# A change to a kernel

A Trainium2 kernel in raw Bass. Each change is traced through the code before it is run; then its result is given, and at the end why.

## The inputs

From the reference program:

~~~python
D_MODEL = 1024
BATCH = 1
SEQ = 256
DEPTH = 2
DEC_BATCH = 1
DEC_SEQ = 256
PAST_LEN = 128
GRID_W = 64
D_FF = 2816
N_EVEN = (DEPTH + 1) // 2
N_ODD = DEPTH // 2
EPS = 1e-6
POOL_WIDTH = D_MODEL // 2
POOL_GROUPS = 4
POOL_GROUP_W = POOL_WIDTH // POOL_GROUPS
POOL_WINDOWS = (2, 4, 8, 16)
HYENA_WIDTH = D_MODEL // 2
HYENA_BANDS = 16
HYENA_EMB = 1 + 2 * HYENA_BANDS
HYENA_FILTER_HIDDEN = 64
HYENA_SHORT = 3
HYENA_MOD_SHIFT = 0.05
HYENA_DECAY_TARGET = 1e-2
HYENA_FAST_DECAY_PCT = 0.3
HYENA_SLOW_DECAY_PCT = 1.5
AB_IN = POOL_WIDTH + 3 * HYENA_WIDTH
AB_OUT = POOL_WIDTH + HYENA_WIDTH
N_HEADS = 16
HEAD_DIM = D_MODEL // N_HEADS
NA_MAX_ROWS = 8
NA_COLS = 16
kernel_name = "hybrid_pool_hyena_natten_encoder"
~~~

The reference program's inputs, by name, type and shape:

~~~text
x_prompt: float32 [1, 256, 1024]
x_sample: float32 [1, 256, 1024]
norm_g: float32 [2, 3, 1024]
ffn_w_gate: float32 [2, 2, 1024, 2816]
ffn_w_up: float32 [2, 2, 1024, 2816]
ffn_w_down: float32 [2, 2, 2816, 1024]
w_in_ab: float32 [1, 1024, 2048]
pool_w: float32 [1, 4, 128, 128]
pool_scale: float32 [1, 512]
short_w: float32 [1, 3, 1536]
short_b: float32 [1, 1536]
filt_w1: float32 [1, 33, 64]
filt_b1: float32 [1, 64]
filt_w2: float32 [1, 64, 64]
filt_b2: float32 [1, 64]
filt_w3: float32 [1, 64, 64]
filt_b3: float32 [1, 64]
filt_freq: float32 [1, 64]
filt_w_out: float32 [1, 64, 1024]
filt_deltas: float32 [1, 1024]
hyena_bias: float32 [1, 512]
w_out_ab: float32 [1, 1024, 1024]
w_qkv: float32 [1, 1024, 3072]
q_norm_g: float32 [1, 64]
k_norm_g: float32 [1, 64]
rpb: float32 [1, 16, 15, 31]
w_o: float32 [1, 1024, 1024]
~~~

## The kernel

This version passes the check below. Parts that the changes do not touch are left out, as marked.

~~~python
from contextlib import ExitStack
import numpy as np
import concourse.bass as bass
from concourse import mybir
F32 = mybir.dt.float32
F32R = mybir.dt.float32r
ACT = mybir.ActivationFunctionType
ALU = mybir.AluOpType
AX = mybir.AxisListType
P = 128
D = 1024
KD = D // P
FF = 2816
KF = FF // P
SEQ = 256
NSEQ = 2
TOK = NSEQ * SEQ
TT = TOK // P
EPS = 1e-6
HEADS = 16
HD = 64
PAIRS = HEADS // 2
GRID_W = 64
ROWS = SEQ // GRID_W
RPB_R, RPB_C = 15, 31
DR = 2 * ROWS - 1
NA_COLS = 16
WINDOWS = (2, 4, 8, 16)
HW = 512
KH = HW // P
EMB, HID = 33, 64
NFREQ = SEQ
PAD = 8
PROW = SEQ + 2 * PAD
MAGIC = 1.5 * 2.0 ** 23
TWO_PI = 2.0 * np.pi
PI_A = 6.28125
PI_B = float(np.float32(np.round((TWO_PI - PI_A) * 2.0 ** 21) / 2.0 ** 21))
PI_C = float(np.float32(TWO_PI - PI_A - PI_B))
SIN_MAX = 3.1415925
C_ID, C_HEAD, C_MEAN, C_EPS, C_T, C_MASK, C_ALL = 0, 128, 130, 131, 132, 134, 198
V_NORM, V_PSCALE, V_SW, V_SB, V_GQ, V_GK, V_B1, V_FREQ, V_ALL = 0, 48, 52, 88, 100, 101, 102, 105, 106
UNIT_CREDIT, EVAC_CREDIT, LOW_CREDIT = 2, 2, 3
SCORE_CREDIT, TURN_CREDIT, VALUE_CREDIT, OUT_CREDIT, COPY_CREDIT, STORE_CREDIT = 4, 2, 2, 1, 1, 16
class Phase:
    def __init__(self, name, iters, slots, ktiles, groups_at):
        self.name, self.iters, self.slots, self.kt, self.groups_at = name, iters, slots, ktiles, groups_at
        self.per = slots
        self.gper = len(groups_at)
    def unit(self, i, j):
        return self.unit0 + self.per * i + j
    def group(self, i, j):
        return self.group0 + self.gper * i + self.groups_at.index(j)
def plan():
    up = lambda n: Phase(f"up{n}", KF // 2, 4, KD, [0, 1, 2, 3])
    down = lambda n: Phase(f"down{n}", KD // 2, 4, KF // 2, [1, 3])
    phases = [up(0), down(0), Phase("w_in", KH, 4, KD, [0, 1, 2, 3]), Phase("w_out", 2, 4, KD, [0, 1, 2, 3]),
              up(1), down(1), up(2), down(2), Phase("qkv", PAIRS, 3, KD, [0, 1, 2]),
              Phase("w_o", 2, 4, KD, [0, 1, 2, 3]), up(3), down(3)]
    unit, group, uses = 0, KD, [0] * 4
    for n, ph in enumerate(phases):
        ph.unit0, ph.group0, ph.uses0 = unit, group, list(uses)
        unit += ph.iters * ph.per
        group += ph.iters * ph.gper
        for s in range(ph.slots):
            uses[s] += ph.iters
        ph.next = phases[n + 1] if n + 1 < len(phases) else None
    return phases
def build_trunk(nc, a, y_prompt, y_sample):
    phases = plan()
    by = {ph.name: ph for ph in phases}
    NEXT_NORM = {"down0": 1, "w_out": 2, "down1": 3, "down2": 4, "w_o": 5}
    NEXT_NORM["down1"] = 3
    NORM_OF = {"up0": 0, "w_in": 1, "up1": 2, "up2": 3, "qkv": 4, "up3": 5}
# ... lines 75 to 80 left out
    w_qkv = a["w_qkv"].rearrange("o (k p) f -> (o p) k f", p=P)
    w_o = a["w_o"].rearrange("o (k p) f -> (o p) k f", p=P)
    bias_dram = nc.dram_tensor("bias_by_column", [GRID_W, HEADS, DR * GRID_W], F32).ap()
    with ExitStack() as ctx:
        def sb(name, shape, dt=F32, where=ctx):
            return where.enter_context(nc.sbuf_tensor(name, shape, dt))
        def sem(name):
            return ctx.enter_context(nc.semaphore(name))
# ... lines 89 to 109 left out
        def region(rows):
            own = ExitStack()
            got = [sb(*r, where=own) for r in rows]
            own.close()
            return got
# ... lines 115 to 146 left out
        bank = [ctx.enter_context(nc.psum_tensor(f"bank{b}", [P, TOK], F32)) for b in range(8)]
# ... lines 148 to 150 left out
        mix_in, toep_in, braw_in = sem("mix_in"), sem("toep_in"), sem("braw_in")
        high, low, unit_done, evac = sem("high"), sem("low"), sem("unit_done"), sem("evac")
        xh_done, xl_done, sq_done, acc_done = sem("xh_done"), sem("xl_done"), sem("sq_done"), sem("acc_done")
        mean_mm, std_done, rwide_done, rbc_mm, rbc_done = (sem("mean_mm"), sem("std_done"), sem("rwide_done"),
# ... lines 155 to 171 left out
        rqk_done = sem("rqk_done")
        kb_mm, kn_done, v_mm, vs_done = sem("kb_mm"), sem("kn_done"), sem("v_mm"), sem("vs_done")
        qh_done, ql_done, kh_done, kl_done = sem("qh_done"), sem("ql_done"), sem("kh_done"), sem("kl_done")
        mask_done, gqk_done, y_ready, y_mm, y_copied = (sem("mask_done"), sem("gqk_done"), sem("y_ready"), sem("y_mm"),
# ... lines 176 to 178 left out
        def settle(eng):
            eng.wait_ge(low, LOW_CREDIT)
        def unit_bank(ph, j):
            if ph.name == "qkv":
                return (0, 1, 0)[j]
            return j // 2 if ph.name.startswith("down") else j
        def unit_source(ph, i, j):
            if ph.name.startswith("up"):
                return (wu if j % 2 else wg)[ffn_of[ph.name], :, :, bass.ds((2 * i + j // 2) * P, P)]
            if ph.name.startswith("down"):
                return wd[ffn_of[ph.name], :, (j % 2) * (KF // 2):(j % 2 + 1) * (KF // 2),
                          bass.ds((2 * i + j // 2) * P, P)]
            if ph.name == "w_in":
                return w_in[:, :, bass.ds((3 - j) * HW + i * P, P)]
            if ph.name == "qkv":
                return w_qkv[:, :, bass.ds(j * D + i * P, P)]
            return (w_out if ph.name == "w_out" else w_o)[:, :, bass.ds((4 * i + j) * P, P)]
        @block.sync
        def _(sp):
# ... lines 198 to 202 left out
            def load(ph, i):
                for j in range(ph.per):
                    sp.wait_ge(low, ph.unit(i, j) - 2 + LOW_CREDIT)
                    sp.dma_start(raw[j][:, 0:ph.kt, :], unit_source(ph, i, j)).then_inc(raw_in[j], 16)
            for ph in phases:
# ... lines 208 to 210 left out
                else:
                    with sp.Fori(0, ph.iters) as i:
                        load(ph, i)
        def early(ph, i, j):
            return ph.name == "w_o" and isinstance(i, int) and i == 0 and j == 2
        def split_place(ph, i, j):
            return (j if ph.name == "qkv" or early(ph, i, j) else j % 2), j
        def ahead(ph, i, j, last):
            if j + 2 < ph.per:
                return ph, i, j + 2
            if last:
                return (ph.next, 0, j + 2 - ph.per) if ph.next else (None, 0, 0)
            return ph, i + 1, j + 2 - ph.per
        def split_high(act, ph, i, j):
            if ph is None:
                return
            w, r = split_place(ph, i, j)
            act.wait_ge(raw_in[r], 16 * (ph.uses0[r] + 1 + i))
            back = 2 if early(ph, i, j) else 1
            act.wait_ge(unit_done, ph.unit(i, j) - back + UNIT_CREDIT)
            act.activation(wh[w][:, 0:ph.kt, :], raw[r][:, 0:ph.kt, :], ACT.Copy).then_inc(high, 1)
        def split_low(dve, ph, i, j):
            if ph is None:
                return
            w, r = split_place(ph, i, j)
            dve.wait_ge(high, ph.unit(i, j) + 1)
            dve.tensor_tensor(wl[w][:, 0:ph.kt, :], raw[r][:, 0:ph.kt, :], wh[w][:, 0:ph.kt, :].bitcast(F32),
                              ALU.subtract).then_inc(low, 1)
        def chunk_base(norm):
            return KD * norm
        def out_chunk(ph, i, j):
            return 2 * i + j // 2 if ph.name.startswith("down") else 4 * i + j
        def phase_loop(eng, ph, body, after_first=None, first=0):
            if after_first or ph.name in NORM_OF or ph.name == "w_o":
                body(0, False)
                if after_first:
                    after_first()
                first = 1
            if ph.iters - 1 > first:
                with eng.Fori(first, ph.iters - 1) as i:
                    body(i, False)
            body(ph.iters - 1, True)
        @block.scalar
        def _(act):
            col = lambda n: vec[:, bass.ds(n, 1)]
            act.dma_start(cst[:, :], a["c_small"]).then_inc(const_in, 16)
            act.dma_start(vrow[:, :], a["v_params"]).then_inc(vec_in, 16)
# ... lines 258 to 261 left out
            def residual(ph, i, j, norm):
                d = out_chunk(ph, i, j)
                act.wait_ge(evac, ph.group(i, j) + 1 + EVAC_CREDIT)
                settle(act)
                residual_parts(norm, d, j // 2 % 2 if ph.name.startswith("down") else j % 2)
            def residual_parts(norm, d, parity):
                act.activation(xh[:, bass.ds(d, 1), :], x[:, bass.ds(d, 1), :], ACT.Copy,
                               scale=col(V_NORM + norm * KD + d)).then_inc(xh_done, 1)
                act.activation(sqtmp[:, parity, :], x[:, bass.ds(d, 1), :], ACT.Square).then_inc(sq_done, 1)
            def norm_std(norm):
                act.wait_ge(mean_mm, norm + 1)
                act.activation(rcol[:, :], bank[7][:, 0:TT], ACT.Sqrt, bias=cst[:, C_EPS:C_EPS + 1]).then_inc(std_done, 1)
            def evacuate(ph, i, j):
                if ph.name.startswith("up"):
                    f = 2 * i + j // 2
                    g, u = ga[j // 2], ua[j // 2]
                    if j % 2 == 0:
                        act.wait_ge(evac, ph.group(i, j) + 1 + EVAC_CREDIT)
                        act.activation(g[:, :], g[:, :], ACT.Silu).then_inc(silu_done, 1)
                    else:
# ... lines 282 to 298 left out
                elif ph.name == "w_in":
                    if j < 3:
                        at = (2 - j) * KH + i
                        dst = x0[:, bass.ds(i, 1), :] if j == 2 else ua[j][:, :]
                        act.wait_ge(evac, ph.group(i, j) + 1 + EVAC_CREDIT)
                        settle(act)
                        act.activation(dst, ga[j % 2][:, :], ACT.Identity, bias=col(V_SB + at),
# ... lines 306 to 311 left out
            for d in range(KD):
                act.wait_ge(evac, d + 1 + EVAC_CREDIT)
                if d >= 2:
                    act.wait_ge(acc_done, d - 1)
# ... lines 316 to 319 left out
            for r in range(DR):
                src = bass.AP(a["rpb"].tensor, (RPB_R // 2 - ROWS + 1 + r) * RPB_C + RPB_C // 2,
                              [[RPB_R * RPB_C, HEADS], [-1, GRID_W], [1, GRID_W]])
                act.dma_start(bias_dram[:, :, r * GRID_W:(r + 1) * GRID_W].rearrange("q h c -> h q c"), src)\
                   .then_inc(toep_in, 16)
            def attention(p, projects, attends, last):
                ph = by["qkv"]
                if projects:
                    if attends:
# ... lines 329 to 335 left out
                    split_high(act, *ahead(ph, p, 0, last))
                    if not attends:
                        norm_std(NORM_OF["qkv"])
                    act.wait_ge(evac, ph.group(p, 0) + 1 + EVAC_CREDIT)
                    act.activation(sqq[:, :], qt[:, :], ACT.Square).then_inc(sqq_done, 1)
                def exps(h):
                    n = 4 * (p - 1) + h
                    act.wait_ge(mx_done, n + 1)
                    for t in range(2):
                        act.activation(sc[:, h, t, :], sc[:, h, t, :], ACT.Exp, bias=nmax[:, h % 2, t:t + 1],
                                       accum_out=rsum[:, h % 2, t:t + 1]).then_inc(exp_done, 1)
                def probs_t(h):
                    n = 4 * (p - 1) + h
                    act.wait_ge(t_mm, n + 1)
                    act.wait_ge(pv_mm, n - 1 + VALUE_CREDIT)
                    act.activation(pt[:, h % 2, :, :], bank[2 if h % 2 else 6][:, :].rearrange("p (k q) -> p k q", k=2), ACT.Copy)\
                       .then_inc(t_done, 1)
# ... lines 353 to 355 left out
                if projects:
                    split_high(act, *ahead(ph, p, 1, last))
                    act.wait_ge(evac, ph.group(p, 1) + 1 + EVAC_CREDIT)
                    act.activation(sqk[:, :], kt[:, :], ACT.Square).then_inc(sqk_done, 1)
                if attends and projects:
                    probs_t(0)
                    probs_t(1)
                    exps(2)
                    exps(3)
                elif attends:
# ... lines 366 to 368 left out
                    probs_t(1)
                    split_high(act, by["w_o"], 0, 2)
                if projects:
                    act.wait_ge(ms_mm, p + 1)
# ... lines 373 to 376 left out
                    act.activation(qh[:, :], qt[:, :], ACT.Copy).then_inc(qh_done, 1)
                    act.wait_ge(kn_done, p + 1)
                    act.activation(kh[:, :], kt[:, :], ACT.Copy).then_inc(kh_done, 1)
                    split_high(act, *ahead(ph, p, 2, last))
# ... lines 381 to 393 left out
            def main_body(ph):
                def body(i, last):
                    for j in range(ph.per):
                        if last and ph.next:
                            evacuate(ph, i, j)
                        if not early(ph, i, j + 2):
                            split_high(act, *ahead(ph, i, j, last))
                        if ph.name in NORM_OF and isinstance(i, int) and i == 0 and j == 0:
                            norm_std(NORM_OF[ph.name])
                        if not last or not ph.next:
                            evacuate(ph, i, j)
                return body
            for ph in phases:
# ... lines 407 to 415 left out
                if ph.name == "down0":
                    for j in range(4):
                        split_high(act, *ahead(ph, 0, j, False))
                        evacuate(ph, 0, j)
                        if j < 3:
# ... lines 421 to 423 left out
                    continue
                if ph.name == "qkv":
                    attention(0, True, False, False)
                    with act.Fori(1, PAIRS - 1) as p:
                        attention(p, True, True, False)
                    attention(PAIRS - 1, True, True, True)
                    attention(PAIRS, False, True, False)
                    continue
                def decays():
                    act.wait_ge(mix_in, 16 * 7)
                    act.activation(absd[:, :], absd[:, :], ACT.Abs).then_inc(dec_done, 1)
                    act.wait_ge(dec_done, 1)
                    for t in range(2):
                        act.activation(decay[:, t, :, :].rearrange("p a c -> p (a c)"), absd[:, :], ACT.Exp,
                                       scale=cst[:, C_T + t:C_T + t + 1]).then_inc(dec_done, 1)
# ... lines 439 to 453 left out
        def _(dve):
            col = lambda n, rows=P: vec[0:rows, bass.ds(n, 1)]
            dve.memset(sqacc[:, :], 0.0).then_inc(low, LOW_CREDIT)
            for n, (s, credit) in enumerate(((unit_done, UNIT_CREDIT), (evac, EVAC_CREDIT), (s_used, SCORE_CREDIT),
                                             (t_done, TURN_CREDIT), (pv_mm, VALUE_CREDIT), (ol_done, OUT_CREDIT),
                                             (y_copied, COPY_CREDIT), (y_out[0], STORE_CREDIT), (y_out[1], STORE_CREDIT))):
# ... lines 460 to 485 left out
            def part_low(norm, d):
                dve.wait_ge(xh_done, chunk_base(norm) + d + 1)
                dve.scalar_tensor_tensor(out=xl[:, bass.ds(d, 1), :], in0=x[:, bass.ds(d, 1), :],
                                         scalar=col(V_NORM + norm * KD + d), in1=xh[:, bass.ds(d, 1), :].bitcast(F32),
                                         op0=ALU.mult, op1=ALU.subtract).then_inc(xl_done, 1)
            def residual_low(norm, d, parity):
                part_low(norm, d)
                dve.wait_ge(sq_done, chunk_base(norm) + d + 1)
                dve.wait_ge(acc_done, chunk_base(norm) + d)
                dve.tensor_tensor(sqacc[:, :], sqacc[:, :], sqtmp[:, parity, :], ALU.add).then_inc(acc_done, 1)
            def norm_factor(norm):
                dve.wait_ge(std_done, norm + 1)
                dve.reciprocal(rcol[:, :], rcol[:, :]).then_inc(rwide_done, 1)
                dve.wait_ge(rwide_done, 2 * norm + 1)
                dve.tensor_copy(rwide[:, :, :], rcol[:, :].unsqueeze(2).to_broadcast([P, TT, P])).then_inc(rwide_done, 1)
                dve.wait_ge(rbc_mm, norm + 1)
                dve.tensor_copy(rbc[:, :], bank[7][:, :]).then_inc(rbc_done, 1)
                dve.memset(sqacc[:, :], 0.0).then_inc(rbc_done, 1)
                dve.wait_ge(rbc_done, 2 * norm + 2)
            def scaled(ph, i, j, out, b, shape=None):
                dve.wait_ge(unit_done, ph.unit(i, j) + 1 + UNIT_CREDIT)
                src, r = bank[b][:, :], rbc[:, :]
                if shape:
                    src, r = src.rearrange(shape, s=NSEQ), r.rearrange(shape, s=NSEQ)
                dve.tensor_tensor(out, src, r, ALU.mult).then_inc(evac, 1)
            def evacuate(ph, i, j):
                if ph.name.startswith("up"):
# ... lines 513 to 515 left out
                    if j % 2:
                        dve.wait_ge(silu_done, n + f + 1)
                        dve.wait_ge(evac, ph.group(i, j) + 1 + EVAC_CREDIT)
                        dve.tensor_tensor(u[:, :], g[:, :], u[:, :], ALU.mult).then_inc(h_done, 1)
                        dve.wait_ge(hh_done, n + f + 1)
                        dve.tensor_tensor(hl[:, bass.ds(f, 1), :], u[:, :], hh[:, bass.ds(f, 1), :].bitcast(F32),
                                          ALU.subtract).then_inc(hl_done, 1)
                elif ph.name == "w_in":
# ... lines 524 to 528 left out
                    src = ga[j % 2]
                    if not isinstance(n, int) or n > 0:
                        dve.wait_ge(tap_done, 2 * n)
                    scaled(ph, i, j, src[:, :], j)
# ... lines 533 to 546 left out
                elif j in ph.groups_at:
# ... lines 548 to 550 left out
                    b = unit_bank(ph, j)
                    dve.wait_ge(unit_done, ph.unit(i, j) + 1 + UNIT_CREDIT)
                    out = ga[parity][:, :] if ph.name == "down3" else x[:, bass.ds(d, 1), :]
                    dve.scalar_tensor_tensor(out=out, in0=bank[b][:, :], scalar=factor, in1=x[:, bass.ds(d, 1), :],
                                             op0=ALU.mult, op1=ALU.add).then_inc(evac, 1)
                    if ph.name != "down3":
                        residual_low(NEXT_NORM[ph.name], d, parity)
            for d in range(KD):
                dve.wait_ge(x_mm, d + 1)
                dve.tensor_copy(x[:, d, :], bank[d][:, :]).then_inc(evac, 1)
            split_low(dve, phases[0], 0, 0)
            for d in range(KD):
                part_low(0, d)
            split_low(dve, phases[0], 0, 1)
            def attention(p, projects, attends, last):
                ph = by["qkv"]
                def maxima(h):
                    s, a_ = h // 2, h % 2
                    n = 4 * (p - 1) + h
                    dve.wait_ge(s_mm, n + 1)
                    for t in range(2):
                        dve.scalar_tensor_tensor(out=sc[:, h, t, :], in0=bank[4 + h % 2][:, t * SEQ:(t + 1) * SEQ],
                                                 scalar=rqk[:, 0, 2 * s + t, a_:a_ + 1],
                                                 in1=bmask[:, a_, (2 - 2 * t) * GRID_W:(6 - 2 * t) * GRID_W],
                                                 op0=ALU.mult, op1=ALU.add).then_inc(s_used, 1)
                    dve.wait_ge(s_used, 2 * (n + 1) + SCORE_CREDIT)
                    dve.tensor_reduce(nmax[:, h % 2, :], sc[:, h, :, :], AX.X, ALU.max, negate=True)\
                       .then_inc(mx_done, 1)
                def normalise(h):
                    n = 4 * (p - 1) + h
                    dve.wait_ge(exp_done, 2 * n + 2)
                    dve.reciprocal(rsum[:, h % 2, :], rsum[:, h % 2, :]).then_inc(rs_done, 1)
                    dve.wait_ge(rs_done, n + 1)
                    for t in range(2):
                        dve.tensor_scalar(sc[:, h, t, :], sc[:, h, t, :], rsum[:, h % 2, t:t + 1], None,
                                          ALU.mult).then_inc(p_done, 1)
                if projects:
# ... lines 588 to 590 left out
                    split_low(dve, *ahead(ph, p, 0, last))
                    if not attends:
                        norm_factor(NORM_OF["qkv"])
                        scaled(ph, p, 0, qt[:, :], 0)
                if attends:
# ... lines 596 to 605 left out
                if attends:
# ... lines 607 to 609 left out
                    normalise(3)
                    if not projects:
                        split_low(dve, by["w_o"], 0, 2)
                if projects:
                    dve.wait_ge(ms_std, p + 1)
# ... lines 615 to 619 left out
                    dve.scalar_tensor_tensor(out=kt[:, :], in0=kt[:, :], scalar=gqk[:, 0:1], in1=bank[3][:, :],
                                             op0=ALU.mult, op1=ALU.mult).then_inc(kn_done, 1)
                    if attends:
                        dve.wait_ge(v_mm, p)
# ... lines 624 to 629 left out
            def main_body(ph):
                def body(i, last):
                    for j in range(ph.per):
                        if last and ph.next:
                            evacuate(ph, i, j)
                        if not early(ph, i, j + 2):
                            split_low(dve, *ahead(ph, i, j, last))
                        if ph.name in NORM_OF and isinstance(i, int) and i == 0 and j == 0:
                            norm_factor(NORM_OF[ph.name])
                        if not last or not ph.next:
                            evacuate(ph, i, j)
                return body
            for ph in phases:
                if ph.name == "w_in":
                    dve.wait_ge(pad_done, 1)
                if ph.name == "down0":
                    for j in range(4):
                        split_low(dve, *ahead(ph, 0, j, False))
                        evacuate(ph, 0, j)
                        if j < 3:
                            filter_layer(j)
                    phase_loop(dve, ph, main_body(ph), first=1)
                    continue
                if ph.name == "qkv":
                    attention(0, True, False, False)
                    with dve.Fori(1, PAIRS - 1) as p:
                        attention(p, True, True, False)
                    attention(PAIRS - 1, True, True, True)
                    attention(PAIRS, False, True, False)
                    continue
                def filter_in_time():
                    for t in range(2):
                        for half in range(2):
                            n = 2 * t + half
                            dve.wait_ge(filt_mm, n + 1)
                            dve.wait_ge(dec_done, 2 + t)
                            dve.scalar_tensor_tensor(out=filt[:, t, half, :], in0=decay[:, t, half, :], scalar=0.05,
                                                     in1=bank[4 + n][:, :], op0=ALU.add, op1=ALU.mult)\
                               .then_inc(filt_done, 1)
                    dve.wait_ge(filt_done, 4)
                    dve.memset(filt[0:1, 0, 1, :], 0.0).then_inc(filt_done, 1)
                    dve.wait_ge(filt_done, 5)
                    dve.tensor_tensor(hsum[:, :, :], filt[:, :, 0, :], filt[:, :, 1, :], ALU.add).then_inc(filt_done, 1)
                    dve.tensor_tensor(hdif[:, :, :], filt[:, :, 0, :], filt[:, :, 1, :], ALU.subtract)\
                       .then_inc(filt_done, 1)
                    dve.wait_ge(filt_done, 7)
                    dve.tensor_tensor(hsum[0:1, 0, :], hsum[0:1, 0, :], hbias[:, :], ALU.add).then_inc(filt_done, 1)
                phase_loop(dve, ph, main_body(ph), after_first=filter_in_time if ph.name == "w_in" else None)
                if ph.name == "w_in":
                    dve.wait_ge(kf_done, 4)
                    dve.wait_ge(tap_done, 6 * KH)
                    for n in range(4):
                        s, m = n // 2, n % 2
                        part = [ga[0], ua[0]] if n % 2 == 0 else [ga[1], ua[1]]
                        if n >= 2:
                            dve.wait_ge(spec_done, 2 * (n - 1))
                        for cs in range(2):
                            dve.wait_ge(u_mm, 2 * n + cs + 1)
                            b = bank[4 + 2 * (n % 2) + cs]
                            for k in range(2):
                                out = spec[:, s, k, m, :] if cs == 0 else part[k][:, :]
                                dve.tensor_tensor(out, b[:, :], kf[:, k if cs == 0 else 1 - k, m, :], ALU.mult)\
                                   .then_inc(prod_done, 1)
                    for g in range(4):
                        dve.wait_ge(ah_done, g + 1)
                        dve.scalar_tensor_tensor(out=al[:, g, :], in0=bank[2 + g % 2][:, :],
                                                 scalar=col(V_PSCALE + g), in1=ah[:, g, :].bitcast(F32),
                                                 op0=ALU.mult, op1=ALU.subtract).then_inc(al_done, 1)
                    for c in range(KH):
                        dve.wait_ge(inv_mm, c + 1)
                        dve.tensor_tensor(x0[:, c, :], bank[4 + c][:, :], x0[:, c, :], ALU.mult).then_inc(gated, 1)
                        dve.wait_ge(ah_done, 4 + c + 1)
                        dve.tensor_tensor(al[:, 4 + c, :], x0[:, c, :], ah[:, 4 + c, :].bitcast(F32), ALU.subtract)\
                           .then_inc(al_done, 1)
        @block.tensor
        def _(pe):
            def three(out, w, k, b, hi, lo, at, start, stop, between=None):
                pe.matmul(out, wh[w][:, k, :], hi[:, at, :], start=start, stop=False)
                if between:
                    pe.wait_ge(*between)
                pe.matmul(out, wh[w][:, k, :], lo[:, at, :], start=False, stop=False)
                return pe.matmul(out, wl[w][:, k, :], hi[:, at, :], start=False, stop=stop)
            def bank_read(ph, i, j):
                at_start = isinstance(i, int) and i == 0 and j < 2
                look = (1 if at_start else 3) if len(ph.groups_at) == 4 else 0 if ph.name == "qkv" and j == 0 else 1
                return evac, ph.group(i, ph.groups_at[j // 2] if ph.name.startswith("down") else j) - look + EVAC_CREDIT
            def unit(ph, i, j, waits=None, hooks={}, ks=None):
                w = split_place(ph, i, j)[0]
                half = ph.name.startswith("down")
                first = not half or j % 2 == 0
                ends = j in ph.groups_at
                hi, lo = ((hh, hl) if half else (ah, al) if ph.name == "w_out" else (oh, ol) if ph.name == "w_o"
                          else (xh, xl))
                b = unit_bank(ph, j)
                ks = ks or range(ph.kt)
                if ks[0] == 0:
                    pe.wait_ge(low, ph.unit(i, j) + 1 + LOW_CREDIT)
                if ks[0] == 0 and first and (ph.name == "qkv" or isinstance(i, int) and i == 0 and j == 0):
                    pe.wait_ge(*bank_read(ph, i, j))
                after = None
                if ph.name != "qkv" and ends:
                    after = bank_read(ph, i + (j + 1) // ph.per, (j + 1) % ph.per)
                for k in ks:
                    if k in hooks:
                        hooks[k]()
                    if waits and waits[k]:
                        pe.wait_ge(*waits[k])
                    last = three(bank[b][:, :], w, k, b, hi, lo, k + (KF // 2 if half and j % 2 else 0),
                                 start=first and k == 0, stop=ends and k == ph.kt - 1,
                                 between=after if k == ph.kt - 1 else None)
                if ks[-1] == ph.kt - 1:
                    last.then_inc(unit_done, 1)
            def norm_mean(norm):
                pe.wait_ge(acc_done, chunk_base(norm) + KD)
                for t in range(TT):
                    last = pe.matmul(bank[7][:, t:t + 1], sqacc[:, t * P:(t + 1) * P], cst[:, C_MEAN:C_MEAN + 1],
                                     start=True, stop=True)
                last.then_inc(mean_mm, 1)
            def norm_spread(norm):
                pe.wait_ge(rwide_done, 2 * norm + 2)
                for t in range(TT):
                    last = pe.matmul(bank[7][:, t * P:(t + 1) * P], rwide[:, t, :], ident, start=True, stop=True)
                last.then_inc(rbc_mm, 1)
            pe.wait_ge(const_in, 16)
            pe.wait_ge(vec_in, 16)
            pe.transpose(bank[7][:, 0:V_ALL], vrow[:, :], cst[0:V_ALL, C_ID:C_ID + V_ALL]).then_inc(vec_mm, 1)
            for d in range(KD):
                if d % 4 == 0:
                    pe.wait_ge(x_in[d // 4 * 2], 16)
                    pe.wait_ge(x_in[d // 4 * 2 + 1], 16)
                if d == 7:
                    pe.wait_ge(vec_done, 1)
                for t in range(TT):
                    last = pe.transpose(bank[d][:, t * P:(t + 1) * P], xrow[:, t, d * P:(d + 1) * P], ident)
                last.then_inc(x_mm, 1)
            def filter_layer(n):
                if n == 0:
                    pe.wait_ge(filt_in, 64)
                else:
                    pe.wait_ge(f_sin, n)
                w, z = ((fw1, zT), (fw2, fh), (fw3, fh))[n]
                pe.matmul(bank[6][0:HID, 0:SEQ], w[:, :], z[:, :], start=True, stop=True).then_inc(f_mm, 1)
            def turn_u(i):
                pe.wait_ge(u_done, i + 1)
                if not isinstance(i, int) or i > 0:
                    pe.wait_ge(ut_done, i)
                    pe.wait_ge(filt_done, 4)
                for t in range(TT):
                    last = pe.transpose(bank[7][:, t * P:(t + 1) * P], up[:, t * P:(t + 1) * P], ident)
                last.then_inc(ut_mm, 1)
            def turn_y(d, s):
                pe.wait_ge(evac, by["down3"].group0 + d + 1 + EVAC_CREDIT)
                pe.wait_ge(y_copied, d - 1 + COPY_CREDIT)
                for t in range(TT):
                    last = pe.transpose(bank[2 + s][:, t * P:(t + 1) * P], ga[s][:, t * P:(t + 1) * P], ident)
                last.then_inc(y_mm, 1)
            def attention(p, projects, attends, last_one):
                ph = by["qkv"]
                def scores(s):
                    n = 4 * (p - 1) + 2 * s
                    pe.wait_ge(s_used, 2 * n + SCORE_CREDIT)
                    for t in range(2):
                        at = s * SEQ + t * P
                        for a_ in range(2):
                            rows, out = slice(a_ * HD, (a_ + 1) * HD), bank[4 + a_][:, t * SEQ:(t + 1) * SEQ]
                            keys = slice(s * SEQ, (s + 1) * SEQ)
                            pe.matmul(out, qh[rows, at:at + P], kh[rows, keys], start=True, stop=False)
                            pe.matmul(out, qh[rows, at:at + P], kl[rows, keys], start=False, stop=False)
                            last = pe.matmul(out, ql[rows, at:at + P], kh[rows, keys], start=False, stop=True)
                    last.then_inc(s_mm, 2)
                def turn(h):
                    n = 4 * (p - 1) + h
                    pe.wait_ge(p_done, 2 * n + 2)
                    pe.wait_ge(t_done, n - 1 + TURN_CREDIT)
                    for k in range(2):
                        for t in range(2):
                            last = pe.transpose(bank[2 if h % 2 else 6][:, k * SEQ + t * P:k * SEQ + (t + 1) * P],
                                                sc[:, h, t, k * P:(k + 1) * P], ident)
                    last.then_inc(t_mm, 1)
                def values(h):
                    s, a_ = h // 2, h % 2
                    n = 4 * (p - 1) + h
                    pe.wait_ge(t_done, n + 1 + TURN_CREDIT)
                    for k in range(2):
                        last = pe.matmul(bank[7][a_ * HD:(a_ + 1) * HD, s * SEQ:(s + 1) * SEQ],
                                         vs[:, 2 * s + k, a_ * HD:(a_ + 1) * HD], pt[:, h % 2, k, :],
                                         start=(k == 0), stop=(k == 1))
                    last.then_inc(pv_mm, 1)
                def squares_mean():
                    pe.wait_ge(sqq_done, p + 1)
                    pe.wait_ge(sqk_done, p + 1)
                    if attends:
                        pe.wait_ge(vs_done, p)
                    for a_, sq in enumerate((sqq, sqk)):
                        for t in range(TT):
                            at = a_ * 2 * TT + 2 * t
                            last = pe.matmul(bank[3][:, at:at + 2], sq[:, t * P:(t + 1) * P], cst[:, C_HEAD:C_HEAD + 2],
                                             start=True, stop=True)
                    last.then_inc(ms_mm, 1)
                def key_factor():
                    pe.wait_ge(kw_done, p + 1)
                    for t in range(TT):
                        last = pe.matmul(bank[3][:, t * P:(t + 1) * P], kwide[:, t, :], ident, start=True, stop=True)
                    last.then_inc(kb_mm, 1)
                def turn_values():
                    pe.wait_ge(evac, ph.group(p, 2) + 1 + EVAC_CREDIT)
                    pe.wait_ge(kn_done, p + 1)
                    for t in range(TT):
                        last = pe.transpose(bank[3][:, t * P:(t + 1) * P], vt[:, t * P:(t + 1) * P], ident)
                    last.then_inc(v_mm, 1)
                def first_scores():
                    pe.wait_ge(kl_done, p)
                    pe.wait_ge(ql_done, p)
                    scores(0)
                def second_scores():
                    turn(0)
                    turn(1)
                    scores(1)
                def second_values():
                    values(2)
                    values(3)
                def first_values():
                    pe.wait_ge(vs_done, p)
                    pe.wait_ge(ol_done, p - 1 + OUT_CREDIT)
                    values(0)
                    values(1)
                if not projects:
                    ph, ks = by["w_o"], range(KD - 1)
                    parts = [(ol_done, k + 1 + OUT_CREDIT) for k in range(KD)]
                    unit(ph, 0, 0, waits=parts, ks=ks, hooks={0: first_scores, 5: lambda: scores(1)})
                    pe.wait_ge(evac, ph.group0 - 1 + EVAC_CREDIT)
                    unit(ph, 0, 1, ks=ks, hooks={0: lambda: (turn(0), turn(1)), 3: first_values,
                                                 4: lambda: (turn(2), turn(3)), 5: second_values})
                    for j in range(2):
                        unit(ph, 0, j, waits=parts, ks=[KD - 1])
                    return
                if not attends:
                    unit(ph, 0, 0, waits=[(xl_done, chunk_base(4) + k + 1) for k in range(KD)])
                    unit(ph, 0, 1, hooks={1: lambda: norm_mean(4), 6: lambda: norm_spread(4)})
                    unit(ph, 0, 2, hooks={4: squares_mean, 7: key_factor})
                    turn_values()
                    return
                unit(ph, p, 0)
                first_scores()
                unit(ph, p, 1)
                unit(ph, p, 2, hooks={1: second_scores, 4: first_values, 5: squares_mean, 7: key_factor})
                turn(2)
                turn(3)
                turn_values()
                values(2)
                values(3)
            for ph in phases:
                name = ph.name
                if name == "qkv":
                    attention(0, True, False, False)
                    with pe.Fori(1, PAIRS) as p:
                        attention(p, True, True, False)
                    continue
                def hooks_at(i, j, name=name):
                    if name == "down0" and isinstance(i, int) and j > 0:
                        return {2: lambda: filter_layer(j - 1)}
                    if name == "down3" and j == 2:
                        return {8: lambda: turn_y(2 * i, 0)}
                    if name == "down3" and j == 0 and not (isinstance(i, int) and i == 0):
                        return {8: lambda: turn_y(2 * i - 1, 1)}
                    return {}
                def first(ph=ph, name=name):
                    if name in NORM_OF:
                        norm = NORM_OF[name]
                        unit(ph, 0, 0, waits=[(xl_done, chunk_base(norm) + k + 1) for k in range(KD)])
                        unit(ph, 0, 1, hooks={1: lambda: norm_mean(norm), 6: lambda: norm_spread(norm)})
                        rest = range(2, ph.per)
                    elif name.startswith("down"):
                        done = KF * ffn_of[name]
                        unit(ph, 0, 0, waits=[(hl_done, done + KF - 2)] + [None] * (KF // 2 - 1))
                        unit(ph, 0, 1, waits=[None] * (KF // 2 - 2) + [(hl_done, done + KF - 1), (hl_done, done + KF)],
                             hooks=hooks_at(0, 1))
                        rest = range(2, ph.per)
                    else:
                        if name == "w_o":
                            attention(PAIRS, False, True, False)
                            rest = range(2, ph.per)
                        else:
                            unit(ph, 0, 0, waits=[(al_done, k + 1) for k in range(KD)])
                            rest = range(1, ph.per)
                    for j in rest:
                        unit(ph, 0, j, hooks=hooks_at(0, j))
                    if name == "w_in":
                        turn_u(0)
                        pe.wait_ge(mix_in, 16 * 7)
                        for n in range(4):
                            t, half = n // 2, n % 2
                            if n == 3:
                                pe.wait_ge(ut_done, 1)
                            pe.matmul(bank[4 + n][:, :], h3[:, t * P:(t + 1) * P], fwo[:, half * HW:(half + 1) * HW],
                                      start=True, stop=True).then_inc(filt_mm, 1)
                def body(i, last, ph=ph, name=name):
                    for j in range(ph.per):
                        unit(ph, i, j, hooks=hooks_at(i, j))
                    if name == "w_in":
                        turn_u(i)
                first()
                with pe.Fori(1, ph.iters) as i:
                    body(i, False)
                if name == "down3":
                    turn_y(KD - 1, 1)
                if name == "w_in":
                    pe.wait_ge(filt_done, 8)
                    for n in range(4):
                        cs, m = n // 2, n % 2
                        if n == 3:
                            pe.wait_ge(ut_done, KH)
                        for t in range(2):
                            last = pe.matmul(bank[4 + n][:, :], dft[:, cs, t, m * P:(m + 1) * P],
                                             (hdif if cs else hsum)[:, t, :], start=(t == 0), stop=(t == 1))
                        last.then_inc(kf_mm, 1)
                    pe.wait_ge(kf_done, 4)
                    for n in range(4):
# ... lines 948 to 950 left out
                        for cs in range(2):
# ... lines 952 to 954 left out
                            last.then_inc(u_mm, 1)
                    pe.wait_ge(evac, ph.group0 + 4 * KH + EVAC_CREDIT)
                    for g in range(4):
                        pe.wait_ge(pooled, g + 1)
                        if g >= 2:
                            pe.wait_ge(al_done, g - 1)
                        pe.matmul(bank[2 + g % 2][:, :].rearrange("p (s t) -> p s t", s=NSEQ), poolw[:, g, :],
                                  ppad[:, g, :, PAD:PAD + SEQ], start=True, stop=True).then_inc(mix_mm, 1)
                    pe.wait_ge(prod_done, 16)
                    for c in range(KH):
# ... lines 965 to 973 left out
        def _(pool):
            pool.wait_ge(low, LOW_CREDIT)
            for d in range(KD):
# ... lines 977 to 979 left out
                pool.tensor_tensor(sqacc[:, :], sqacc[:, :], sqtmp[:, d % 2, :], ALU.add).then_inc(acc_done, 1)
            ph = by["w_in"]
            pool.wait_ge(unit_done, ph.unit0 + UNIT_CREDIT)
            pool.memset(ppad[:, :, :, :], 0.0).then_inc(pad_done, 1)
            pool.wait_ge(mix_in, 16 * 7)
            step = 0
            for g, w in enumerate(WINDOWS):
                if g:
                    pool.wait_ge(pooled, g)
                pool.wait_ge(evac, ph.group(g, 3) + 1 + EVAC_CREDIT)
                src, lo, hi = ppad[:, g, :, :], 0, PROW
                for n in range(g + 1):
# ... lines 992 to 1014 left out
            def mask(p, attends):
                pool.wait_ge(braw_in, 32 * (p + 1))
                if attends:
                    pool.wait_ge(mx_done, 4 * p)
                pool.tensor_tensor(bmask[:, :, :].rearrange("p h (r c) -> p (h r) c", c=GRID_W),
                                   braw[:, :, :].rearrange("p h (r c) -> p (h r) c", c=GRID_W),
                                   cst[:, C_MASK:C_MASK + GRID_W].unsqueeze(1).to_broadcast([P, 12, GRID_W]), ALU.add)\
                    .then_inc(mask_done, 1)
            def low_parts(p):
                pool.wait_ge(qh_done, p + 1)
                pool.tensor_tensor(ql[:, :], qt[:, :], qh[:, :].bitcast(F32), ALU.subtract).then_inc(ql_done, 1)
                pool.wait_ge(kh_done, p + 1)
                pool.tensor_tensor(kl[:, :], kt[:, :], kh[:, :].bitcast(F32), ALU.subtract).then_inc(kl_done, 1)
            mask(0, False)
            low_parts(0)
            with pool.Fori(1, PAIRS) as p:
                mask(p, True)
                low_parts(p)
def constants():
# ... lines 1034 to 1058 left out
_INS = ["x_prompt", "x_sample", "norm_g", "ffn_w_gate", "ffn_w_up", "ffn_w_down", "w_in_ab", "pool_w", "pool_scale",
        "short_w", "short_b", "filt_w1", "filt_b1", "filt_w2", "filt_b2", "filt_w3", "filt_b3", "filt_freq",
        "filt_w_out", "filt_deltas", "hyena_bias", "w_out_ab", "w_qkv", "q_norm_g", "k_norm_g", "rpb", "w_o"]
def parameter_rows(g):
    rows = [g["norm_g"].reshape(-1, P), g["pool_scale"].reshape(-1, P), g["short_w"].reshape(-1, P),
            g["short_b"].reshape(-1, P)]
    rows += [np.tile(g[name], (1, 2)) for name in ("q_norm_g", "k_norm_g", "filt_b1", "filt_b2", "filt_b3", "filt_freq")]
    return np.concatenate(rows)
def kernel(**inputs):
    import concourse.bacc as bacc
    from concourse.bass_utils import run_bass_kernel_spmd
    nc = bacc.Bacc("TRN2", target_bir_lowering=False, num_devices=1)
    given = {name: np.ascontiguousarray(inputs[name]) for name in _INS}
    given.update(constants(), v_params=parameter_rows(given))
    arrays = {f"in_{name}": v for name, v in given.items()}
    args = {name: nc.dram_tensor(f"in_{name}", v.shape, mybir.dt.from_np(v.dtype), kind="ExternalInput").ap()
            for name, v in given.items()}
    outs = [nc.dram_tensor(name, (1, SEQ, D), F32, kind="ExternalOutput").ap() for name in ("y_prompt", "y_sample")]
# ... lines 1077 to 1080 left out
~~~

## The check

Each version is built for the chip and then run in the instruction-level simulator with its race detector on. The run must end, and the outputs must be finite and agree with the reference within bounds. A version can fail by a data race, a semaphore race, a deadlock, NaN or inf, wrong values, a read of memory that it has not written, or a refusal by the build. The simulator fills memory that was never written with NaN and refuses most reads of bytes that still belong to an earlier tile. The race detector takes semaphore waits and drains, with what follows from them, as order. Queue order serves between TensorE's matmuls and transposes, except in the row-tile case below; on another engine it does not order a compute instruction's write after an earlier compute instruction's read, whatever the distance. It also counts as data races, when nothing orders them, two engines on one PSUM bank and 32-partition quadrant, reads included; two matmuls from different row tiles of one tiling mode into one bank and quadrant; and two Pool instructions in which different Q7 cores both read or both write the same 16 partitions, the cores being counted from each operand's start partition. A wait on an engine's compute instruction covers its earlier compute instructions. Most reads of SBUF or PSUM bytes last written under another tensor's name are refused, padding included.

## Change 1, to the kernel above

~~~diff
--- before.py
+++ after.py
@@ -711,6 +711,8 @@
                 return pe.matmul(out, wl[w][:, k, :], hi[:, at, :], start=False, stop=stop)
             def bank_read(ph, i, j):
                 at_start = isinstance(i, int) and i == 0 and j < 2
+                if ph.name == "w_o" and at_start and j == 0:
+                    return evac, ph.group0 + EVAC_CREDIT
                 look = (1 if at_start else 3) if len(ph.groups_at) == 4 else 0 if ph.name == "qkv" and j == 0 else 1
                 return evac, ph.group(i, ph.groups_at[j // 2] if ph.name.startswith("down") else j) - look + EVAC_CREDIT
             def unit(ph, i, j, waits=None, hooks={}, ks=None):
@@ -806,9 +808,9 @@
                             last = pe.transpose(bank[2 if h % 2 else 6][:, k * SEQ + t * P:k * SEQ + (t + 1) * P],
                                                 sc[:, h, t, k * P:(k + 1) * P], ident)
                     last.then_inc(t_mm, 1)
-                def values(h):
+                def values(pair, h):
                     s, a_ = h // 2, h % 2
-                    n = 4 * (p - 1) + h
+                    n = 4 * pair + h
                     pe.wait_ge(t_done, n + 1 + TURN_CREDIT)
                     for k in range(2):
                         last = pe.matmul(bank[7][a_ * HD:(a_ + 1) * HD, s * SEQ:(s + 1) * SEQ],
@@ -832,8 +834,8 @@
                         last = pe.matmul(bank[3][:, t * P:(t + 1) * P], kwide[:, t, :], ident, start=True, stop=True)
                     last.then_inc(kb_mm, 1)
                 def turn_values():
-                    pe.wait_ge(evac, ph.group(p, 2) + 1 + EVAC_CREDIT)
-                    pe.wait_ge(kn_done, p + 1)
+                    pe.wait_ge(evac, by["qkv"].group(p - 1, 2) + 1 + EVAC_CREDIT)
+                    pe.wait_ge(kn_done, p)
                     for t in range(TT):
                         last = pe.transpose(bank[3][:, t * P:(t + 1) * P], vt[:, t * P:(t + 1) * P], ident)
                     last.then_inc(v_mm, 1)
@@ -845,21 +847,25 @@
                     turn(0)
                     turn(1)
                     scores(1)
-                def second_values():
-                    values(2)
-                    values(3)
                 def first_values():
                     pe.wait_ge(vs_done, p)
                     pe.wait_ge(ol_done, p - 1 + OUT_CREDIT)
-                    values(0)
-                    values(1)
+                    values(p - 1, 0)
+                    values(p - 1, 1)
+                def second_values(pair):
+                    values(pair, 2)
+                    values(pair, 3)
+                def leftovers():
+                    turn_values()
+                    if not isinstance(p, int) or p > 1:
+                        second_values(p - 2)
                 if not projects:
                     ph, ks = by["w_o"], range(KD - 1)
                     parts = [(ol_done, k + 1 + OUT_CREDIT) for k in range(KD)]
-                    unit(ph, 0, 0, waits=parts, ks=ks, hooks={0: first_scores, 5: lambda: scores(1)})
+                    unit(ph, 0, 0, waits=parts, ks=ks, hooks={1: leftovers, 2: first_scores, 6: lambda: scores(1)})
                     pe.wait_ge(evac, ph.group0 - 1 + EVAC_CREDIT)
                     unit(ph, 0, 1, ks=ks, hooks={0: lambda: (turn(0), turn(1)), 3: first_values,
-                                                 4: lambda: (turn(2), turn(3)), 5: second_values})
+                                                 4: lambda: (turn(2), turn(3)), 5: lambda: second_values(p - 1)})
                     for j in range(2):
                         unit(ph, 0, j, waits=parts, ks=[KD - 1])
                     return
@@ -867,22 +873,19 @@
                     unit(ph, 0, 0, waits=[(xl_done, chunk_base(4) + k + 1) for k in range(KD)])
                     unit(ph, 0, 1, hooks={1: lambda: norm_mean(4), 6: lambda: norm_spread(4)})
                     unit(ph, 0, 2, hooks={4: squares_mean, 7: key_factor})
-                    turn_values()
                     return
-                unit(ph, p, 0)
+                unit(ph, p, 0, hooks={2: leftovers})
                 first_scores()
                 unit(ph, p, 1)
                 unit(ph, p, 2, hooks={1: second_scores, 4: first_values, 5: squares_mean, 7: key_factor})
                 turn(2)
                 turn(3)
-                turn_values()
-                values(2)
-                values(3)
             for ph in phases:
                 name = ph.name
                 if name == "qkv":
                     attention(0, True, False, False)
-                    with pe.Fori(1, PAIRS) as p:
+                    attention(1, True, True, False)
+                    with pe.Fori(2, PAIRS) as p:
                         attention(p, True, True, False)
                     continue
                 def hooks_at(i, j, name=name):
~~~

### Trace

1. Hunks in order.
 - `bank_read`: for `w_o`, i = 0, j = 0, it waits for `evac` at `ph.group0 + EVAC_CREDIT` instead of one less (bank 0).
 - `values(pair, h)`: takes the pair explicitly, n = 4·pair + h (bank 7, `t_done`, `pv_mm`).
 - `turn_values`: now turns pair p−1, with waits on `by["qkv"].group(p - 1, 2) + 1` and `kn_done` p (bank 3, `vt`, `v_mm`).
 - `second_values(pair)` and a new `leftovers`: `turn_values`, then values 2 and 3 of pair p−2 when p > 1.
 - `w_o` unit 0 hooks become 1: leftovers, 2: first scores, 6: scores(1). Unit 1 hook 5 uses pair p−1.
 - `attention(0)` drops `turn_values`. The middle trips run `leftovers` at k = 2 of unit 0, and the tail loses `turn_values`, `values(2)`, `values(3)`.
 - `attention(1)` is peeled; the loop starts at 2.

 Parts of ACT's and DVE's `attention` are left out (329-335, 353-355, 381-393, 596-605, 624-629), so the copies into `vs`, `oh` and `ol` are not printed.

2. Counts per trip.
 - p = 0: no turn.
 - p = 1: `turn_values` for pair 0, `v_mm` = 1. No second values, since p is an int not above 1. First values of pair 0 have n = 0, 1.
 - p = 2 (register): turn for pair 1, `v_mm` = 2, then pair 0 with n = 2, 3, then pair 1 with n = 4, 5.
 - p = 7: turn for pair 6, pair 5 n = 22, 23, then pair 6 n = 24, 25.
 - p = 8: turn for pair 7, `v_mm` = 8, pair 6 n = 26, 27, then pair 7 n = 28 to 31.

 Every n occurs once and in ascending order, so `pv_mm` still ends at 32 plus credit and each `pv_mm` threshold names the same matmul as before. Without the peel, a register p = 1 would have run pair −1; the peel prevents that.

3. Names: in the `not projects` branch `ph` is rebound to `w_o`. `turn_values` now uses `by["qkv"]`; at p = 8 its threshold is group(7,2)+1, which equals `w_o.group0`. This is right.

4. Bank 0 at `w_o`. `unit_bank` gives qkv j = 2 bank 0, so `w_o` unit 0 overwrites what DVE reads for (7,2). Formerly the trailing `turn_values` waited for that evacuation on PE. It has moved behind k = 0 of `w_o` unit 0. Is the first matmul then unprotected? The new `bank_read` line waits for `evac` ≥ group0 + credit, all qkv groups including (7,2). Unit 1 uses bank 1, last read for (7,1), and its explicit `ph.group0 - 1` covers it.

5. Bank 0 inside the loop. Unit (p,0) has look 0: `evac` ≥ group(p,0), meaning (p−1,2) is read out. Unit (p,2) has look 1, covering (p,0). Unit (p,1) waits through group(p,0)−1+1, which covers the bank 1 reader (p−1,1). None relied on the removed tail waits.

6. Bank 3. It holds the key factor of pair p−1 until DVE's `kn_done`; `turn_values` waits for `kn_done` p, the p-th increment, pair p−1. The next writer is `squares_mean` in unit (p,2), which waits for `vs_done` p, the copy of pair p−1. At p = 8 `first_values` waits for `vs_done` 8 in unit 1, before unit (0,3) takes bank 3. No two users overlap.

7. `vt`. DVE waits for `v_mm` p before evacuating group (p,2). The turn of pair p−1 now comes in unit (p,0), earlier on PE than unit (p,2), so the wait can be met and the overwrite follows the read.

8. `vs`. Values 2 and 3 of pair p−2 read the old `vs` after `v_mm` reaches p. Could the copy of pair p−1 overwrite it early? The former tail had the same relative order: turn, then values. `v_mm` alone did not protect the copy then, so its order had to come from a later event: `pv_mm`, or something behind it such as `s_mm` or `unit_done`. All of those still follow on PE: `first_scores` and the end of unit (p,0) come after `leftovers`. The copy's line is left out, but none of these candidate orders is weakened.

9. `pt`. `probs_t(h)` waits for `pv_mm` ≥ n−1 + credit, so value n−2 is finished. For n = 4(p−1), that is value 2 of pair p−2, issued in leftovers before turn(0). Values 2 and 3 wait for their own `t_done`. Both directions close.

10. Bank 7. First values of pair p−1 wait for `ol_done` p−1 + credit, the outputs of pair p−2, whose second half is now written in unit (p,0), earlier in queue order. The accumulation in bank 0 stays open around the hooks, but hooked matmuls start groups only in banks 3, 7 and others; the Trainium skill's PSUM page limits the clearing by a first matmul to its own bank and quadrants.

11. Deadlock between trips. Leftovers in attention(p) need unit (p,0) to start: `low` for (p,0), split by DVE from `ahead(p−1, 1)`, and the evacuation of (p−1,2). They also need `t_done` of pair p−2, produced by ACT. If DVE waited for the outputs of pair p−2 before evacuating (p−1,2), the ring would close. The printed `dve.wait_ge(v_mm, p)` is the natural guard of `vt` and stands before lines 624-629, which suggests the evacuation comes directly after it; the remaining order is unseen and is not guessed at. ACT's split for (p,1) needs unit (p−1,2) only, and stands before ACT's omitted tail. No printed line forms a cycle.

12. Deadlock in `w_o`. Unit 0 at k = 0 waits for one output (pair 0), and hook 1 runs before the k = 1 wait. Pair 6's values are issued there, so the k = 6 wait for seven outputs can be met. Pair 5's output, needed at k = 5, was fed at p = 7. `scores(1)` at hook 6 has n = 30 and needs 60 uses, from DVE's maxima 0 and 1 of pair 7, fed by hook 2. Unit 1 then runs turn(0), turn(1), first values, turn(2), turn(3) and second values of pair 7; the k = 7 parts come last. This closes.

13. Matmul legality: `values` and `turn_values` keep their operands and shapes. Scores still send the two row halves to banks 4 and 5 separately, so no new row-tile meeting arises.

14. Weighing. The riskiest access is `w_o` unit 0 into bank 0 after the wait moved away, closed by `return evac, ph.group0 + EVAC_CREDIT`. The remaining doubt is a cycle through the omitted DVE tail. The forecast is a pass, with deadlock the likeliest alternative.

Verdict before the run: it passes the check (chance of passing: 84 in 100).

### Result

The version passed the check.

## Why change 1 passed

A near version failed with a data race:

~~~text
PsumBankConflict: PSUM bank conflict (core 0): DVE READ(bank0) and the earlier PE WRITE(bank0) both use PSUM bank 0, partitions 0-31, and nothing orders them: the earlier instruction is PE instruction #6519 and engine DVE is only synchronized with PE instructions through #6508.
Prior Instruction I-6622 :  PE Matmult out=[dt.float32@bank0_set:[[512, 128], [1, 512]]] in=[dt.float32r@oh_set:[[4096, 128], [1, 512]], dt.float32r@wl0_set:[[1408, 128], [1, 128]]] start_tensor_calc=False stop_tensor_calc=False tile_size=(128, 128) tile_position=(0, 0) 
[cut]
~~~

From that version to this one:

~~~diff
--- before.py
+++ after.py
@@ -712,4 +712,6 @@
             def bank_read(ph, i, j):
                 at_start = isinstance(i, int) and i == 0 and j < 2
+                if ph.name == "w_o" and at_start and j == 0:
+                    return evac, ph.group0 + EVAC_CREDIT
                 look = (1 if at_start else 3) if len(ph.groups_at) == 4 else 0 if ph.name == "qkv" and j == 0 else 1
                 return evac, ph.group(i, ph.groups_at[j // 2] if ph.name.startswith("down") else j) - look + EVAC_CREDIT
~~~

The place most easily broken is PSUM bank 0 at the seam from qkv to `w_o`. `unit_bank` puts qkv slot 2 in bank 0, and `w_o` unit 0 writes bank 0 too. In the passing kernel the tail `turn_values()` of p = 7 made PE wait for `evac` at `ph.group(p, 2) + 1`, so DVE had read (7,2) before `w_o` began. The change moves that wait into `leftovers`, hook 1 of `w_o` unit 0, after the k = 0 matmuls. The general formula gives `ph.group0 - 1 + EVAC_CREDIT` for slot 0, which covers evacuations only through (7,1).

The near version has exactly that gap. Its message pairs a DVE read of bank 0 with a PE matmul of `oh` and `wl0`: likely the (7,2) evacuation and the third matmul at k = 0. DVE was synchronized with PE only through #6508, and the matmul is #6519.

The added `return evac, ph.group0 + EVAC_CREDIT` waits for all qkv groups before the first matmul; since group(7,2) + 1 equals `w_o.group0`, the read is ordered first. The rule, two engines on one bank and quadrant unordered, comes from the check, the message and the PSUM page alike. On a chip: not run.

The trace in hindsight. The forecast was right. Step 4 decided it: it saw that the old `turn_values` wait had ordered bank 0 and that the new `bank_read` line replaces it; the near version's message confirms that risk.

Step 11 is false in "needs unit (p−1,2) only": `split_high` also waits on `raw_in[r]`. The `unit_done` part is right, since unit(p,1) − 1 completed units end at (p−1,2).

Step 7's evacuation after `v_mm` and step 8's ordering of the `vs` copy rest on left-out lines, as does step 11's guess at the DVE tail. The pass settles, for the simulator, the doubt about a cycle there and any race on `vt` or `vs`. The recounted pair numbers, n from 0 to 31, hold.

To carry over. When a PE wait is moved later into hooks of a following matmul unit, check which PSUM bank that unit's first matmuls overwrite before the hook runs, and recompute its own wait against the last reader of that bank.
